# A change to a kernel

A Trainium2 kernel in Tile. Each change is traced through the code before it is run; then its result is given, and at the end why.

## The reference

~~~python
import jax, jax.numpy as jnp
from jax import lax
import numpy as np
D_MODEL = 1024
BATCH = 1
SEQ = 2048
DEPTH = 1
MIX_W = D_MODEL
POOL_W = MIX_W // 2
POOL_GROUPS = 4
POOL_GC = POOL_W // POOL_GROUPS
POOL_WINDOWS = (2, 4, 8, 16)
RWKV_C = MIX_W - POOL_W
HEAD_N = 64
N_HEAD = RWKV_C // HEAD_N
DECAY_LORA = 64
ICLR_LORA = 64
GATE_LORA = 128
SHIFT_COLS = 3 * RWKV_C + DECAY_LORA + ICLR_LORA + GATE_LORA
IN_COLS = POOL_W + SHIFT_COLS
D_FF = ((8 * D_MODEL // 3 + 255) // 256) * 256
RMS_EPS = 1e-6
GN_EPS = 64e-5
kernel_name = "hybrid_pool_rwkv7_adaln_block"
def _rmsnorm(x, g):
    xf = x.astype(jnp.float32)
    y = xf * lax.rsqrt(jnp.mean(xf * xf, axis=-1, keepdims=True) + RMS_EPS)
    return (y * g.astype(jnp.float32)).astype(x.dtype)
def _modulate(h, shift, scale):
    return h * (1.0 + scale[:, None, :]) + shift[:, None, :]
def _token_shift(z):
    return jnp.pad(z, ((0, 0), (1, 0), (0, 0)))[:, :-1]
def _pool_mixer(u, pool_w, pool_scale):
    B, T, _ = u.shape
    uf = u.astype(jnp.float32).reshape(B, T, POOL_GROUPS, POOL_GC)
    cs = jnp.cumsum(uf, axis=1)
    t = jnp.arange(T)
    pooled = []
    for gi, w in enumerate(POOL_WINDOWS):
        csg = cs[:, :, gi]
        prev = jnp.pad(csg, ((0, 0), (w, 0), (0, 0)))[:, :T]
        cnt = jnp.minimum(t + 1, w).astype(jnp.float32)[None, :, None]
        pooled.append((csg - prev) / cnt)
    d = (jnp.stack(pooled, axis=2) - uf).astype(u.dtype)
    y = jnp.einsum('btgc,gcd->btgd', d, pool_w).reshape(B, T, POOL_W)
    return y * pool_scale
def _rwkv7_step(S, inp):
    r, w, k, v, a_vec, b_vec = inp
    sa = jnp.einsum('bhij,bhj->bhi', S, a_vec)
    S = S * w[:, :, None, :] + sa[..., None] * b_vec[:, :, None, :] + v[..., None] * k[:, :, None, :]
    y = jnp.einsum('bhij,bhj->bhi', S, r)
    return S, y
def _rwkv7_mixer(z, w0, w_decay_up, a0, w_iclr_up, w_gate_up, k_k, k_a, r_k, lnx_w, lnx_b):
    B, T, _ = z.shape
    f32 = jnp.float32
    cuts = np.cumsum([RWKV_C, RWKV_C, RWKV_C, DECAY_LORA, ICLR_LORA])
    r, k, v, xw, xa, xg = jnp.split(z, [int(i) for i in cuts], axis=-1)
    w_log = -jax.nn.softplus(-(w0 + jnp.tanh(xw) @ w_decay_up)) - 0.5
    decay = jnp.exp(-jnp.exp(w_log.astype(f32)))
    a = jax.nn.sigmoid(a0 + xa @ w_iclr_up)
    g = jax.nn.sigmoid(xg) @ w_gate_up
    heads = lambda t_: t_.astype(f32).reshape(B, T, N_HEAD, HEAD_N)
    kk = heads(k * k_k)
    kk = kk / jnp.maximum(jnp.sqrt(jnp.sum(kk * kk, axis=-1, keepdims=True)), 1e-12)
    k = k * (1.0 + (a - 1.0) * k_a)
    rh, kh, vh, wh, ah = heads(r), heads(k), heads(v), heads(decay), heads(a)
    tm = lambda t_: jnp.moveaxis(t_, 1, 0)
    S0 = jnp.zeros((B, N_HEAD, HEAD_N, HEAD_N), f32)
    _, y = lax.scan(_rwkv7_step, S0, (tm(rh), tm(wh), tm(kh), tm(vh), tm(-kk), tm(kk * ah)))
    y = jnp.moveaxis(y, 0, 1)
    mu = jnp.mean(y, axis=-1, keepdims=True)
    var = jnp.mean(jnp.square(y - mu), axis=-1, keepdims=True)
    yn = ((y - mu) * lax.rsqrt(var + GN_EPS)).reshape(B, T, RWKV_C) * lnx_w + lnx_b
    bonus = jnp.sum(rh * kh * r_k.astype(f32).reshape(N_HEAD, HEAD_N), axis=-1, keepdims=True) * vh
    out = (yn + bonus.reshape(B, T, RWKV_C)) * g
    return out.astype(z.dtype)
def setup_inputs(seed: int = 0) -> dict:
    key = jax.random.key(seed)
    ks = iter(jax.random.split(key, 32))
    f32 = jnp.float32
    nrm = lambda shape, s: jax.random.normal(next(ks), shape, f32) * s
    uni = lambda shape, lo, hi: jax.random.uniform(next(ks), shape, f32, lo, hi)
    L, D, C = DEPTH, D_MODEL, RWKV_C
    return {
        "x": nrm((BATCH, SEQ, D), 1.0),
        "c": nrm((BATCH, D), 1.0),
        "ada_w": nrm((L, D, 6 * D), D ** -0.5),
        "ada_b": nrm((L, 6 * D), 0.02),
        "norm1_g": 1.0 + nrm((L, D), 0.02),
        "w_in": nrm((L, D, IN_COLS), D ** -0.5),
        "mu_shift": uni((L, SHIFT_COLS), 0.05, 0.95),
        "pool_w": nrm((L, POOL_GROUPS, POOL_GC, POOL_GC), POOL_GC ** -0.5),
        "pool_scale": 1.0 + nrm((L, POOL_W), 0.1),
        "w0": uni((L, C), -6.0, -1.0),
        "w_decay_up": nrm((L, DECAY_LORA, C), 0.5 * DECAY_LORA ** -0.5),
        "a0": nrm((L, C), 0.1),
        "w_iclr_up": nrm((L, ICLR_LORA, C), 0.5 * ICLR_LORA ** -0.5),
        "w_gate_up": nrm((L, GATE_LORA, C), GATE_LORA ** -0.5),
        "k_k": 0.85 + nrm((L, C), 0.02),
        "k_a": 1.0 + nrm((L, C), 0.02),
        "r_k": nrm((L, C), 0.1),
        "lnx_w": 1.0 + nrm((L, C), 0.02),
        "lnx_b": nrm((L, C), 0.02),
        "w_out": nrm((L, MIX_W, D), MIX_W ** -0.5),
        "norm2_g": 1.0 + nrm((L, D), 0.02),
        "w_ffn_gu": nrm((L, D, 2 * D_FF), D ** -0.5),
        "w_ffn_down": nrm((L, D_FF, D), D_FF ** -0.5),
        "final_g": 1.0 + nrm((D,), 0.02),
    }
def reference(x, c, ada_w, ada_b, norm1_g, w_in, mu_shift, pool_w, pool_scale, w0, w_decay_up, a0,
              w_iclr_up, w_gate_up, k_k, k_a, r_k, lnx_w, lnx_b, w_out, norm2_g, w_ffn_gu,
              w_ffn_down, final_g):
    c_act = jax.nn.silu(c)
    for i in range(DEPTH):
        mod = c_act @ ada_w[i] + ada_b[i]
        sh1, sc1, g1, sh2, sc2, g2 = jnp.split(mod, 6, axis=-1)
        h = _modulate(_rmsnorm(x, norm1_g[i]), sh1, sc1)
        z = h @ w_in[i]
        u_pool = z[..., :POOL_W]
        zr = z[..., POOL_W:]
        zr = zr + (_token_shift(zr) - zr) * mu_shift[i]
        y_pool = _pool_mixer(u_pool, pool_w[i], pool_scale[i])
        y_rwkv = _rwkv7_mixer(zr, w0[i], w_decay_up[i], a0[i], w_iclr_up[i], w_gate_up[i],
                              k_k[i], k_a[i], r_k[i], lnx_w[i], lnx_b[i])
        mix = jnp.concatenate([y_pool, y_rwkv], axis=-1) @ w_out[i]
        x = x + g1[:, None, :] * mix
        h2 = _modulate(_rmsnorm(x, norm2_g[i]), sh2, sc2)
        gate, up = jnp.split(h2 @ w_ffn_gu[i], 2, axis=-1)
        x = x + g2[:, None, :] * ((jax.nn.silu(gate) * up) @ w_ffn_down[i])
    return _rmsnorm(x, final_g)
_drawn_inputs = setup_inputs
def setup_inputs(seed=0):
    import zlib
    import numpy as np
    out = dict(_drawn_inputs(seed))
    spreads = {}
    factors = {'norm1_g': 4.846,
     'w_decay_up': 10.176,
     'a0': 5.698,
     'k_a': 3.525,
     'lnx_w': 200.0,
     'lnx_b': 200.0,
     'norm2_g': 20.513,
     'final_g': 24.374,
     'pool_scale': 6.029,
     'k_k': 64.0}
    for name, (base, spread) in spreads.items():
        noise = np.random.default_rng([zlib.crc32(name.encode()), seed]).standard_normal(out[name].shape)
        drawn = base * np.exp(spread * noise) if base else spread * noise
        out[name] = __import__('jax').numpy.asarray(drawn.astype(out[name].dtype))
    for name, factor in factors.items():
        out[name] = (out[name] * factor).astype(out[name].dtype)
    return out
~~~

## The kernel

This version passes the check below. Parts that the changes do not touch are left out, as marked.

~~~python
import math
import concourse.bass as bass
import concourse.tile as tile
from concourse import mybir
F32 = mybir.dt.float32
F32R = mybir.dt.float32r
AF = mybir.ActivationFunctionType
ALU = mybir.AluOpType
PSUM = bass.MemoryType.PSUM
DRAM = bass.MemoryType.DRAM
D = 1024
T = 2048
KT = D // 128
TB = 512
NB = T // TB
CH = 64
NC = TB // CH
FT = 22
NZ = 18
WINS = (2, 4, 8, 16)
DEC = -0.5 * math.exp(-0.5)
COLS = {}
# ... lines 23 to 29 left out
NCOLS = _o
CONSTS = {}
# ... lines 32 to 35 left out
NCONST = _o
OUT_PLAN = (
# ... lines 38 to 43 left out
OUT_ORDER = [o for step in OUT_PLAN for o in step]
def build(tc, io):
    nc = tc.nc
    V, S, G, P, Q = nc.vector, nc.scalar, nc.gpsimd, nc.tensor, nc.sync
    dram = tc.alloc_tile_pool(name="dram", bufs=1, space=DRAM)
    keep = tc.alloc_tile_pool(name="keep", bufs=1)
    wp = tc.alloc_tile_pool(name="wp", bufs=1)
    col = keep.tile([128, NCOLS], F32, name="col")
    Q.dma_start(col, io["cols"])
    cst = keep.tile([128, NCONST], F32, name="cst")
    Q.dma_start(cst, io["consts"])
    def C(n):
        o, w = CONSTS[n]
        return cst[:, o : o + w]
    def K(n, i=None):
        o, w = COLS[n]
        return col[:, o : o + w] if i is None else col[:, o + i : o + i + 1]
    ident = C("id")
    one1 = keep.tile([128, 1], F32, name="one1")
    G.memset(one1, 1.0)
    sums = keep.tile([128, 3, 128], F32R, name="sums")
    raw = wp.tile([128, 8, 128], F32, tag="wraw", bufs=3, name="sums0")
# ... lines 66 to 68 left out
    bd, cmat, ones = (sums[:, i, :] for i in range(3))
    dAR = [dram.tile([NC, 128, 4, 128], F32, name=f"dAR{b}") for b in range(NB)]
    dBH = [dram.tile([NC, 128, 4, 128], F32, name=f"dBH{b}") for b in range(NB)]
    dGM = [dram.tile([NC, 128, 4, 2, 128], F32, name=f"dGM{b}") for b in range(NB)]
    dN = [dram.tile([128, 32, 32], F32, name=f"dN{b}") for b in range(NB)]
    dV = dram.tile([128, 4, 64 + T], F32, name="dV")
    dBV = [dram.tile([128, 4, TB], F32, name=f"dBV{b}") for b in range(NB)]
    dG = [dram.tile([128, 4, TB], F32, name=f"dG{b}") for b in range(NB)]
    dPM = [dram.tile([128, 4, TB], F32, name=f"dPM{b}") for b in range(NB)]
    dX2 = [dram.tile([128, KT, TB], F32, name=f"dX2{b}") for b in range(NB)]
    pcs = keep.tile([128, NB * NC, 4], F32, name="pcs")
    def wload(src, n=8):
        raw = wp.tile([128, 8, 128], F32, tag="wraw", bufs=3, name="wraw")
        Q.dma_start(raw[:, :n, :], src)
        return raw
    def wsplit(raw, n=8):
        hi = wp.tile([128, 8, 128], F32R, tag="whi", bufs=2, name="whi")
        lo = wp.tile([128, 8, 128], F32R, tag="wlo", bufs=2, name="wlo")
        S.copy(hi[:, :n, :], raw[:, :n, :])
        V.tensor_tensor(lo[:, :n, :], raw[:, :n, :], hi[:, :n, :].bitcast(F32), op=ALU.subtract)
        return hi, lo
# ... lines 90 to 107 left out
    def mm3(ps, w, x, start, stop):
        P.matmul(ps, w[0], x[0], start=start, stop=False)
        P.matmul(ps, w[0], x[1], start=False, stop=False)
        P.matmul(ps, w[1], x[0], start=False, stop=stop)
    def mm2(ps, w, x):
        P.matmul(ps, w, x[0], start=True, stop=False)
        P.matmul(ps, w, x[1], start=False, stop=True)
    def parts(pool, tag, src, bufs, n=TB, eng=None):
        hi = pool.tile([128, n], F32R, tag=tag, name="hi", bufs=bufs)
        lo = pool.tile([128, n], F32R, tag=tag, name="lo", bufs=bufs)
        S.copy(hi, src)
        (eng or V).tensor_tensor(lo, src, hi.bitcast(F32), op=ALU.subtract)
        return hi, lo
    eps = keep.tile([128, 2], F32, name="eps")
    G.memset(eps[:, 0:1], 1e-6)
    G.memset(eps[:, 1:2], 64e-5)
    cact = keep.tile([128, 8], F32, name="cact")
    th8 = keep.tile([128, 8], F32, name="th8")
# ... lines 126 to 128 left out
    omm = keep.tile([128, 14], F32, name="omm")
    V.tensor_scalar(omm, K("mu"), -1.0, 1.0, op0=ALU.mult, op1=ALU.add)
    halves = keep.tile([128, 16], F32, name="halves")
# ... lines 132 to 136 left out
    mod = keep.tile([128, 48], F32, name="mod")
    gs = keep.tile([128, 16], F32, name="gs")
    G1, G2 = gs[:, 0:8], gs[:, 8:16]
    def ada_steps(acc, psum, ptag, pbufs, j, tile_of):
        for k in range(KT):
            w = tile_of(k)
            if k == 0:
                V.tensor_scalar(acc, w, cact[:, k : k + 1], None, op0=ALU.mult)
            else:
                V.scalar_tensor_tensor(acc, w, cact[:, k : k + 1], acc, op0=ALU.mult, op1=ALU.add)
            yield
        ps = psum.tile([128, TB], F32, tag=ptag, name="ada", bufs=pbufs)
        for m in range(8):
            P.matmul(ps[:, m : m + 1], acc[:, m * 128 : m * 128 + 128], one1, start=True, stop=True)
        V.tensor_tensor(mod[:, 8 * j : 8 * j + 8], ps[:, 0:8], K("ab")[:, 8 * j : 8 * j + 8], op=ALU.add)
    def rms_scale(pool, psum, ptag, pbufs, xs):
        acc = pool.tile([128, TB], F32, tag="acc", name="acc", bufs=1)
        for k in range(KT):
            if k == 0:
                S.square(acc, xs[k])
            else:
                sq = pool.tile([128, TB], F32, tag="nt", name="sq", bufs=2)
                S.square(sq, xs[k])
                G.tensor_tensor(acc, acc, sq, op=ALU.add)
        ps = psum.tile([128, TB], F32, tag=ptag, name="ms", bufs=pbufs)
        mm2(ps, ones, parts(pool, "hl2", acc, 2))
        rs = pool.tile([128, TB], F32, tag="rs", name="rs", bufs=1)
        S.activation(rs, ps, AF.Ln, bias=eps[:, 0:1], scale=1.0 / D)
        S.activation(rs, rs, AF.Exp, scale=-0.5)
        return rs
    def norm(xs, rs, gain):
        for k in range(KT):
            V.scalar_tensor_tensor(xs[k], xs[k], gain[:, k : k + 1], rs, op0=ALU.mult, op1=ALU.mult)
    def split(xs, shift, hh, hl):
        for k in range(KT):
            sh = shift[:, k : k + 1]
            S.activation(hh[:, k, :], xs[k], AF.Identity, bias=sh)
            V.scalar_tensor_tensor(hl[:, k, :], xs[k], sh, hh[:, k, :].bitcast(F32), op0=ALU.add, op1=ALU.subtract)
    def invert(pool, N):
        W = pool.tile([128, 32, 32], F32, name="W", bufs=1)
        G.memset(W, 0.0)
        G.memset(W.rearrange("p a b -> p (a b)")[:, 0:1024:33], 1.0)
        for t in range(31, 0, -1):
            n = 32 - t
            tmp = pool.tile([128, 256], F32, tag="itmp", name="itmp", bufs=2)
            tv = tmp[:, : t * n].rearrange("p (s c) -> p s c", c=n)
            V.tensor_tensor(
                tv,
                N[:, t, 0:t].unsqueeze(2).to_broadcast([128, t, n]),
                W[:, t, t:32].unsqueeze(1).to_broadcast([128, t, n]),
                op=ALU.mult,
            )
            V.tensor_tensor(W[:, 0:t, t:32], W[:, 0:t, t:32], tv, op=ALU.add)
        return W
    p0 = tc.alloc_tile_pool(name="p0", bufs=1, reuse_waits="tile")
    ps0 = tc.alloc_tile_pool(name="ps0", bufs=1, space=PSUM)
    def load_x(b):
        xs = []
        for k in range(KT):
            xt = p0.tile([128, TB], F32, tag="xt", name="xt", bufs=8)
            Q.dma_start(xt, io["xT"][k, :, b * TB : (b + 1) * TB])
            xs.append(xt)
        return xs
    def ada_first(j, tags):
        acc = p0.tile([128, 1024], F32, tag="W", name="aacc", bufs=1)
        big = []
        for i, tag in enumerate(tags):
            t = p0.tile([128, 4, 1024], F32, tag=tag, name="adaw")
            for k in range(4):
                Q.dma_start(t[:, k, :], io["ada"][j, 4 * i + k].rearrange("p a b -> p (a b)"))
            big.append(t)
        return ada_steps(acc, ps0, "lo", 2, j, lambda k: big[k // 4][:, k % 4, :])
    first = ada_first(1, ("hh", "hl"))
    xs = load_x(0)
    for _ in first:
        pass
    V.scalar_tensor_tensor(G1, mod[:, 8:16], 1.0, K("n1"), op0=ALU.add, op1=ALU.mult)
    first = ada_first(0, ("gm", "hh"))
    rs = rms_scale(p0, ps0, "lo", 2, xs)
    norm(xs, rs, G1)
    for _ in first:
        pass
    def ada_rest():
        for j in (2, 3, 4, 5):
            acc = p0.tile([128, 1024], F32, tag="W", name="aacc", bufs=1)
            yield from ada_steps(acc, ps0, "lo", 2, j, lambda k: wload(io["ada"][j, k]).rearrange("p a b -> p (a b)"))
        V.scalar_tensor_tensor(G2, mod[:, 32:40], 1.0, K("n2"), op0=ALU.add, op1=ALU.mult)
    rest = ada_rest()
    zv = p0.tile([128, 4, 64], F32, tag="tmp", name="zv", bufs=5)
    G.memset(zv, 0.0)
    Q.dma_start(dV[:, :, 0:64], zv)
    lw = wload(io["lora"]).rearrange("p a b -> p (a b)")
    lwh, lwl = parts(p0, "lw", lw, 2, n=1024)
    pw = p0.tile([128, 4, 128], F32, tag="tmp", name="pw", bufs=5)
    Q.dma_start(pw, io["poolw"])
    pwh, pwl = parts(p0, "pw", pw.rearrange("p a b -> p (a b)"), 2)
    carry = [p0.tile([128, 16], F32, name=f"carry{i}") for i in range(2)]
    halo = [p0.tile([128, 4, 16], F32, name=f"halo{i}") for i in range(2)]
    G.memset(carry[0], 0.0)
    G.memset(halo[0], 0.0)
    gmask = C("gm").unsqueeze(1).to_broadcast([128, 4, 128])
    for b in range(NB):
        hh = p0.tile([128, KT, TB], F32R, name="hh")
        hl = p0.tile([128, KT, TB], F32R, name="hl")
        split(xs, mod[:, 0:8], hh, hl)
        def project(ct):
            w = next(stream)
            ps = ps0.tile([128, TB], F32, tag="mm", name="z", bufs=4)
            for k in range(KT):
                mm3(ps, (w[0][:, k, :], w[1][:, k, :]), (hh[:, k, :], hl[:, k, :]), k == 0, k == KT - 1)
            if b >= 2:
                next(rest, None)
            return ps
        def tmp_tile(name):
            return p0.tile([128, TB], F32, tag="tmp", name=name, bufs=5)
        def small_psum(name):
            return ps0.tile([128, TB], F32, tag="lo", name=name, bufs=2)
        def shifted(ct, tag, bufs=1):
            j = ct - 4
            ps = project(ct)
            t1 = tmp_tile("t1")
            S.activation(t1, ps, AF.Copy, scale=omm[:, j : j + 1])
            z = p0.tile([128, TB], F32, tag=tag, name=tag, bufs=bufs)
            prev, new = carry[b % 2], carry[(b + 1) % 2]
            V.scalar_tensor_tensor(z[:, 1:TB], ps[:, 0 : TB - 1], K("mu", j), t1[:, 1:TB], op0=ALU.mult, op1=ALU.add)
            V.scalar_tensor_tensor(z[:, 0:1], prev[:, j : j + 1], K("mu", j), t1[:, 0:1], op0=ALU.mult, op1=ALU.add)
            V.tensor_copy(new[:, j : j + 1], ps[:, TB - 1 : TB])
            return z
        ds = []
        def pool_out(g):
            pm = small_psum("pm")
            c0 = slice(g * 128, g * 128 + 128)
            mm3(pm, (pwh[:, c0], pwl[:, c0]), ds[g], True, True)
            yp = tmp_tile("yp")
            S.activation(yp, pm, AF.Copy, scale=K("ps", g))
            Q.dma_start(dPM[b][:, g, :], yp)
        def pool_mixer():
            for g in range(4):
                w = WINS[g]
                ps = project(g)
                ub = p0.tile([128, 16 + TB], F32, name="ub", bufs=2)
                G.tensor_copy(ub[:, 0:16], halo[b % 2][:, g, :])
                S.copy(ub[:, 16:], ps)
                G.tensor_copy(halo[(b + 1) % 2][:, g, :], ub[:, TB : TB + 16])
                cur = ub
                s = 1
                while s < w:
                    nxt = p0.tile([128, 16 + TB], F32, tag="ua", name="ua", bufs=2)
                    lo = 2 * s - 1
                    G.tensor_tensor(nxt[:, lo:], cur[:, lo:], cur[:, lo - s : 16 + TB - s], op=ALU.add)
                    cur, s = nxt, 2 * s
                d = tmp_tile("d")
                V.scalar_tensor_tensor(d, cur[:, 16:], 1.0 / w, ub[:, 16:], op0=ALU.mult, op1=ALU.subtract)
                if b == 0:
                    ic = C("ic")[:, 16 * g : 16 * g + 16]
                    V.tensor_tensor(d[:, 0:16], cur[:, 16:32], ic, op=ALU.mult)
                    V.tensor_tensor(d[:, 0:16], d[:, 0:16], ub[:, 16:32], op=ALU.subtract)
                if g:
                    pool_out(g - 1)
                ds.append(parts(p0, "dp", d, 4))
            pool_out(3)
        if b + 1 < NB:
            pool_mixer()
        xwa = shifted(16, "zv_", 2)
        xg = shifted(17, "zr", 2)
        S.activation(xwa[0:64, :], xwa[0:64, :], AF.Tanh)
        lah, lal = parts(p0, "la", xwa, 2)
        S.activation(xg, xg, AF.Tanh, scale=0.5)
        V.tensor_scalar(xg, xg, 0.5, 0.5, op0=ALU.mult, op1=ALU.add)
        lgh, lgl = parts(p0, "lg", xg, 2)
        if b + 1 < NB:
            xs = load_x(b + 1)
            rs = rms_scale(p0, ps0, "lo", 2, xs)
            norm(xs, rs, G1)
        N = p0.tile([128, 32, 32], F32, name="N")
        for ct in range(4):
# ... lines 313 to 317 left out
            c1 = slice(512 + ct * 128, 512 + ct * 128 + 128)
            pd = small_psum("pd")
            mm3(pd, (lwh[0:64, c0], lwl[0:64, c0]), (lah[0:64, :], lal[0:64, :]), True, True)
            thd = p0.tile([128, TB], F32, tag="tm2", name="thd", bufs=4)
            S.activation(thd, pd, AF.Tanh, bias=w0h[:, ct : ct + 1], scale=0.5)
            pa = small_psum("pa")
            mm3(pa, (lwh[64:128, c0], lwl[64:128, c0]), (lah[64:128, :], lal[64:128, :]), True, True)
            tha = p0.tile([128, TB], F32, tag="tm2", name="tha", bufs=4)
            S.activation(tha, pa, AF.Tanh, bias=a0h[:, ct : ct + 1], scale=0.5)
            pg = small_psum("pg")
            mm3(pg, (lwh[:, c1], lwl[:, c1]), (lgh, lgl), True, True)
            gt = tmp_tile("gt")
            S.copy(gt, pg)
            Q.dma_start(dG[b][:, ct, :], gt)
            sq = tmp_tile("sqk")
            S.activation(sq, zk, AF.Square, scale=K("kk", ct))
            pn = small_psum("pn")
            mm2(pn, bd, parts(p0, "hl2", sq, 2, eng=G))
            rn = p0.tile([128, TB], F32, tag="tm2", name="rn", bufs=4)
            V.tensor_scalar(rn, pn, 1e-24, None, op0=ALU.max)
# ... lines 338 to 340 left out
            cum = p0.tile([128, TB], F32, tag="tm2", name="cum", bufs=4)
            V.tensor_tensor_scan(cum, C("sm"), thd, 0.0, op0=ALU.mult, op1=ALU.add)
            cum3 = cum.rearrange("p (c t) -> p c t", t=CH)
            pp = p0.tile([128, NC, CH + 1], F32, name="pp")
            G.memset(pp[:, :, 0:1], 1.0)
            S.activation(pp[:, :, 1 : CH + 1], cum3, AF.Exp, scale=DEC)
            pi = p0.tile([128, NC, CH], F32, name="pi")
            S.activation(pi, cum3, AF.Exp, scale=-DEC)
            G.tensor_copy(pcs[:, b * NC : (b + 1) * NC, ct : ct + 1], pp[:, :, CH : CH + 1])
            kn = p0.tile([128, TB], F32, name="kn")
            V.scalar_tensor_tensor(kn, zk, K("kk", ct), rn, op0=ALU.mult, op1=ALU.mult)
            kn3 = kn.rearrange("p (c t) -> p c t", t=CH)
            ar = p0.tile([128, NC, 2, CH], F32, tag="ar", name="ar")
            bk = p0.tile([128, NC, 2, CH], F32, tag="bk", name="bk")
# ... lines 355 to 358 left out
            q = p0.tile([128, TB], F32, name="q")
# ... lines 360 to 365 left out
            bh = p0.tile([128, NC, 128], F32, name="bh")
            G.tensor_tensor(bh, bk2, pp[:, :, CH : CH + 1].to_broadcast([128, NC, 128]), op=ALU.mult)
            Q.dma_start(dBH[b][:, :, ct, :].rearrange("c p t -> p c t"), bh)
            V.scalar_tensor_tensor(q, zr, K("rk", ct), q, op0=ALU.mult, op1=ALU.mult)
            pb = small_psum("pb")
            mm2(pb, bd, parts(p0, "hl2", q, 2, eng=G))
            bv = tmp_tile("bv")
            V.tensor_tensor(bv, pb, zvv, op=ALU.mult)
            Q.dma_start(dBV[b][:, ct, :], bv)
            if ct % 2 == 0:
                gm = p0.tile([128, 2, NC, 2, 128], F32, name="gm")
            for hf in range(2):
                for par in range(2):
                    ps = ps0.tile([128, 4, 128], F32, tag="gr", name="gr", bufs=2)
                    r = slice(64 * par, 64 * par + 64)
                    for c in range(4):
                        P.matmul(ps[:, c, :], bk2[r, 4 * hf + c, :], ar2[r, 4 * hf + c, :], start=True, stop=True)
                    V.tensor_tensor(gm[:, ct % 2, 4 * hf : 4 * hf + 4, par, :], ps, gmask, op=ALU.mult)
            Q.dma_start(
                dGM[b][:, :, ct].rearrange("c p a t -> p c (a t)"), gm[:, ct % 2].rearrange("p c a t -> p c (a t)")
            )
            if ct % 2 == 1:
                g5 = gm.rearrange("p x c a t -> p (x c a) t")
                for bi in range(2):
                    q0 = 64 * bi + 32 * (ct // 2)
                    r = slice(32 * bi, 32 * bi + 32)
                    V.transpose(N[q0 : q0 + 32, :, :], g5[r, :, r].rearrange("p u t -> p t u"))
        if b + 1 == NB:
            pool_mixer()
        if b == 0:
            Q.dma_start(dN[0], invert(p0, N))
        else:
            Q.dma_start(dN[b], N)
    for _ in rest:
        pass
    ps0.release()
    p0.release()
    p1 = tc.alloc_tile_pool(name="p1", bufs=2, reuse_waits="tile")
    ps1 = tc.alloc_tile_pool(name="ps1", bufs=1, space=PSUM, reuse_waits="tile")
    Sb = [p1.tile([128, 4, 128], F32, name=f"Sb{i}", bufs=1) for i in range(2)]
    G.memset(Sb[0], 0.0)
    G.memset(Sb[1], 0.0)
    MT = [p1.tile([64, 4, NC, 2, 64], F32, name=f"MT{i}", bufs=1) for i in range(2)]
    for m in MT:
        G.memset(m[32:64].rearrange("p a c h t -> p (a c h) t")[:, :, 0:32], 0.0)
    def diagonals(b):
        N = p1.tile([128, 32, 32], F32, name="N1", bufs=1)
        Q.dma_start(N, dN[b])
        W = invert(p1, N) if b else N
        mt = MT[b % 2]
        mu = mt.rearrange("p a c h t -> p (a c h) t")
        m11 = p1.tile([32, 4, NC, 2, 32], F32, name="m11", bufs=1)
        mm = m11.rearrange("p a c h t -> p (a c h) t")
        for g in range(2):
            us = slice(32 * g, 32 * g + 32)
            for bi in range(2):
                q0 = 64 * bi + 32 * g
                r = slice(32 * bi, 32 * bi + 32)
                V.transpose(mu[r, us, r].rearrange("p u c -> p c u"), W[q0 : q0 + 32].rearrange("p s c -> p c s"))
            V.transpose(mm[:, us, :].rearrange("p u j -> p j u"), W[32 * g : 32 * g + 32])
        return mt, m11
    def chunk(b, c, mt, m11, yh, yl):
        cc = b * NC + c
        sb, sn = Sb[cc % 2], Sb[(cc + 1) % 2]
        g = p1.tile([128, 8, 128], F32, tag="cg", name="cg", bufs=3)
        Q.dma_start(g, dGM[b][c].rearrange("p x a t -> p (x a) t"))
        a = p1.tile([128, 4, 128], F32, tag="car", name="car")
        Q.dma_start(a, dAR[b][c])
        bh = p1.tile([128, 4, 128], F32, tag="cbh", name="cbh")
        Q.dma_start(bh, dBH[b][c])
        v = p1.tile([128, 4, 128], F32, tag="cv", name="cv")
        Q.dma_start(v, dV[:, :, cc * CH : cc * CH + 128])
        qs = p1.tile([64, 8, 32], F32, tag="qs", name="qs")
        ps = ps1.tile([128, 8, 32], F32, tag="gr", name="pq", bufs=1)
# ... lines 440 to 442 left out
        ps = ps1.tile([128, 8, 32], F32, tag="gr", name="pq2", bufs=1)
# ... lines 444 to 446 left out
        uv = p1.tile([128, 8, 64], F32, tag="uv", name="uv")
        ps = ps1.tile([128, 4, 128], F32, tag="tr", name="trv")
# ... lines 449 to 451 left out
        bt = p1.tile([128, 8, 64], F32, tag="bt", name="bt")
        ps = ps1.tile([128, 4, 128], F32, tag="tr", name="trb")
# ... lines 454 to 456 left out
        pss = p1.tile([128, 4, 64], F32, tag="pss", name="pss")
# ... lines 458 to 460 left out
        px = ps1.tile([64, 8, 64], F32, tag="px", name="px")
# ... lines 462 to 468 left out
        xx = p1.tile([64, 8, 64], F32, tag="xx", name="xx")
        S.copy(xx, px)
        pu = ps1.tile([128, 8, 64], F32, tag="us", name="pu")
# ... lines 472 to 474 left out
        pn = ps1.tile([128, 4, 64], F32, tag="us", name="pn")
# ... lines 476 to 481 left out
        py = ps1.tile([128, 4, 64], F32, tag="py", name="py")
# ... lines 483 to 487 left out
        t = slice(c % 4 * CH, c % 4 * CH + CH)
        S.copy(yh[:, :, t], py)
        V.tensor_tensor(yl[:, :, t], py, yh[:, :, t].bitcast(F32), op=ALU.subtract)
    HB = TB // 2
    HB = TB // 2
    def into(hi, lo, t):
        S.copy(hi, t)
        V.tensor_tensor(lo, t, hi.bitcast(F32), op=ALU.subtract)
    def mixer_norm(b, hf, yh, yl, mh, ml):
        cols = slice(hf * HB, hf * HB + HB)
        def t1(name):
            return p1.tile([128, HB], F32, tag="t1", name=name, bufs=8)
        for ct in range(4):
            bv = t1("bv1")
            Q.dma_start(bv, dBV[b][:, ct, cols])
            gg = t1("gg")
            Q.dma_start(gg, dG[b][:, ct, cols])
            pc = ps1.tile([128, HB], F32, tag="gn", name="pc", bufs=1)
            mm2(pc, cmat, (yh[:, ct, :], yl[:, ct, :]))
            ce = t1("ce")
            S.copy(ce, pc)
            sq = t1("sq1")
            S.square(sq, pc)
            pv = ps1.tile([128, HB], F32, tag="gn", name="pv", bufs=1)
            mm2(pv, bd, parts(p1, "hl2", sq, 4, n=HB))
            S.activation(sq, pv, AF.Ln, bias=eps[:, 1:2], scale=1.0 / 64)
            S.activation(sq, sq, AF.Exp, scale=-0.5)
            V.tensor_tensor(ce, ce, sq, op=ALU.mult)
            V.tensor_scalar(ce, ce, K("lw", ct), K("lb", ct), op0=ALU.mult, op1=ALU.add)
            V.tensor_tensor(ce, ce, bv, op=ALU.add)
            V.tensor_tensor(ce, ce, gg, op=ALU.mult)
            into(mh[:, ct, cols], ml[:, ct, cols], ce)
    rwkv_part = {}
    def out_proj(part, lo, hi):
        b, lo, hi = lo // TB, lo % TB, (hi - 1) % TB + 1
        if part:
            mh, ml = rwkv_part[b]
        else:
            mh = p1.tile([128, 4, TB], F32R, tag="mph", name="mph", bufs=1)
            ml = p1.tile([128, 4, TB], F32R, tag="mpl", name="mpl", bufs=1)
            for g in range(4):
                t = p1.tile([128, TB], F32, tag="xr", name="pm", bufs=4)
                Q.dma_start(t, dPM[b][:, g, :])
                into(mh[:, g, :], ml[:, g, :], t)
        for m in range(KT):
            w = next(stream)
            xr = p1.tile([128, TB], F32, tag="xr", name="xr", bufs=4)
            Q.dma_start(xr[:, lo:hi], dX2[b][:, m, lo:hi] if part else io["xT"][m, :, b * TB + lo : b * TB + hi])
            ps = ps1.tile([128, TB], F32, tag="mm", name="po", bufs=2)
            for k in range(4):
                mm3(ps[:, lo:hi], (w[0][:, k, :], w[1][:, k, :]), (mh[:, k, lo:hi], ml[:, k, lo:hi]), k == 0, k == 3)
            V.scalar_tensor_tensor(
                xr[:, lo:hi], ps[:, lo:hi], mod[:, 16 + m : 17 + m], xr[:, lo:hi], op0=ALU.mult, op1=ALU.add
            )
            Q.dma_start(dX2[b][:, m, lo:hi], xr[:, lo:hi])
    nxt = diagonals(0)
    for b in range(NB):
        inv = nxt
        for hf in range(2):
            yh = p1.tile([128, 4, HB], F32R, tag="yh", name="yh", bufs=3)
            yl = p1.tile([128, 4, HB], F32R, tag="yl", name="yl", bufs=3)
            for c in range(4 * hf, 4 * hf + 4):
                chunk(b, c, *inv, yh, yl)
            if hf == 0:
                mh = p1.tile([128, 4, TB], F32R, tag="mh", name="mh", bufs=1)
                ml = p1.tile([128, 4, TB], F32R, tag="ml", name="ml", bufs=1)
                rwkv_part[b] = mh, ml
                if b:
                    out_proj(*OUT_PLAN[b][0])
            mixer_norm(b, hf, yh, yl, mh, ml)
        if b + 1 < NB:
            nxt = diagonals(b + 1)
        for o in OUT_PLAN[b][1 if b else 0 :]:
            out_proj(*o)
    for o in OUT_PLAN[NB]:
        out_proj(*o)
    ps1.release()
    p1.release()
    p2 = tc.alloc_tile_pool(name="p2", bufs=2, reuse_waits="tile")
    ps2 = tc.alloc_tile_pool(name="ps2", bufs=1, space=PSUM, reuse_waits="tile")
    def load_x2(b):
        xs = []
        for k in range(KT):
            t = p2.tile([128, TB], F32, tag="x2t", name="x2t", bufs=8)
            Q.dma_start(t, dX2[b][:, k, :])
            xs.append(t)
        rs = rms_scale(p2, ps2, "ms", 2, xs)
        norm(xs, rs, G2)
        return xs
    xs = load_x2(0)
    for b in range(NB):
        h2h = p2.tile([128, KT, TB], F32R, tag="h2h", name="h2h", bufs=1)
        h2l = p2.tile([128, KT, TB], F32R, tag="h2l", name="h2l", bufs=1)
        split(xs, mod[:, 24:32], h2h, h2l)
        ah = p2.tile([128, FT, TB], F32R, tag="ah", name="ah", bufs=1)
        al = p2.tile([128, FT, TB], F32R, tag="al", name="al", bufs=1)
        for f in range(FT):
            pp = []
            for half in range(2):
                w = next(stream)
                ps = ps2.tile([128, TB], F32, tag="gu", name="gu", bufs=4)
                for k in range(KT):
                    mm3(ps, (w[0][:, k, :], w[1][:, k, :]), (h2h[:, k, :], h2l[:, k, :]), k == 0, k == KT - 1)
                pp.append(ps)
            th = p2.tile([128, TB], F32, tag="th", name="th")
            S.activation(th, pp[0], AF.Tanh, scale=0.5)
            V.scalar_tensor_tensor(th, th, 1.0, pp[0], op0=ALU.add, op1=ALU.mult)
            V.scalar_tensor_tensor(th, th, 0.5, pp[1], op0=ALU.mult, op1=ALU.mult)
            S.copy(ah[:, f, :], th)
            V.tensor_tensor(al[:, f, :], th, ah[:, f, :].bitcast(F32), op=ALU.subtract)
        if b + 1 < NB:
            xs = load_x2(b + 1)
        x3 = []
        for m in range(KT):
            ps = ps2.tile([128, TB], F32, tag="dn", name="dn", bufs=2)
            for f0 in range(0, FT, 8):
                n = min(8, FT - f0)
                w = next(stream)
                for i in range(n):
                    f = f0 + i
                    mm3(ps, (w[0][:, i, :], w[1][:, i, :]), (ah[:, f, :], al[:, f, :]), f == 0, f == FT - 1)
            xr = p2.tile([128, TB], F32, tag="xr2", name="xr2")
            Q.dma_start(xr, dX2[b][:, m, :])
            o = p2.tile([128, TB], F32, tag="x3", name="x3", bufs=8)
            V.scalar_tensor_tensor(o, ps, mod[:, 40 + m : 41 + m], xr, op0=ALU.mult, op1=ALU.add)
            x3.append(o)
        rs = rms_scale(p2, ps2, "ms", 2, x3)
        for m in range(KT):
            S.activation(x3[m], x3[m], AF.Copy, scale=K("fg", m))
            (G if m % 3 == 2 else V).tensor_tensor(x3[m], x3[m], rs, op=ALU.mult)
            Q.dma_start(io["outT"][m, :, b * TB : (b + 1) * TB], x3[m])
    ps2.release()
    p2.release()
    wp.release()
    keep.release()
    dram.release()
def layouts(i):
    import numpy as np
    f = np.float32
    def cols(a, n):
        return np.asarray(a, f).reshape(n, 128).T
    w_in = np.asarray(i["w_in"], f)[0].reshape(KT, 128, NZ, 128).transpose(2, 1, 0, 3)
    w_gu = np.asarray(i["w_ffn_gu"], f)[0].reshape(KT, 128, 2 * FT, 128).transpose(2, 1, 0, 3)
    w_out = np.asarray(i["w_out"], f)[0].reshape(KT, 128, KT, 128).transpose(2, 1, 0, 3)
    w_dn = np.asarray(i["w_ffn_down"], f)[0].reshape(FT, 128, KT, 128).transpose(2, 1, 0, 3)
    ada = np.asarray(i["ada_w"], f)[0].reshape(KT, 128, 6, 8, 128).transpose(2, 0, 1, 3, 4)
    lora = np.concatenate(
        [
# ... lines 636 to 639 left out
    )
    parts = [
        ("c", i["c"]), ("n1", i["norm1_g"]), ("n2", i["norm2_g"]), ("fg", i["final_g"]), ("ab", i["ada_b"]),
        ("mu", i["mu_shift"]), ("ps", i["pool_scale"]), ("w0", i["w0"]), ("a0", i["a0"]), ("kk", i["k_k"]),
        ("ka", i["k_a"]), ("rk", i["r_k"]), ("lw", i["lnx_w"]), ("lb", i["lnx_b"]),
    ]
    allcols = np.concatenate([cols(a, COLS[n][1]) for n, a in parts], axis=1)
    s = np.arange(128)
    t = np.arange(128)
# ... lines 649 to 657 left out
    )
    return {
        "xT": np.asarray(i["x"], f)[0].T.reshape(KT, 128, T),
        "ada": ada, "cols": allcols, "consts": consts, "sums": np.stack([blk, eye - blk / f(64)], axis=1),
         "w_in": w_in, "w_out": w_out, "w_gu": w_gu, "w_dn": w_dn,
        "lora": lora.reshape(128, 8, 128), "poolw": np.asarray(i["pool_w"], f)[0].transpose(1, 0, 2),
    }
def kernel(**inputs):
    import numpy as np
    import concourse.bacc as bacc
    from concourse.bass_utils import run_bass_kernel_spmd
    arrays = {k: np.ascontiguousarray(v, dtype=np.float32) for k, v in layouts(inputs).items()}
    nc = bacc.Bacc("TRN2", target_bir_lowering=False, num_devices=1)
    io = {k: nc.dram_tensor(k, a.shape, F32, kind="ExternalInput").ap() for k, a in arrays.items()}
    io["outT"] = nc.dram_tensor("outT", (KT, 128, T), F32, kind="ExternalOutput").ap()
    with tile.TileContext(nc, schedule_with_timeline_sim=True) as tc:
        build(tc, io)
    r = run_bass_kernel_spmd(nc, [arrays], core_ids=[0])
    return np.ascontiguousarray(np.asarray(r.results[0]["outT"]).reshape(D, T).T).reshape(1, T, D)
~~~

## The check

Each version is built for the chip and then run in the instruction-level simulator with its race detector on. The run must end, and the outputs must be finite and agree with the reference within bounds. A version can fail by a data race, a semaphore race, a deadlock, NaN or inf, wrong values, a read of memory that it has not written, or a refusal by the build. The simulator fills memory that was never written with NaN and refuses most reads of bytes that still belong to an earlier tile. Tile gives a tile its slot at its first write; tiles of one tag take their slots in the order in which the code first writes them, while other ready work may be reordered; a deadlock over slots is found when the kernel is built. The race detector takes semaphore waits and drains, with what follows from them, as order. Queue order serves between TensorE's matmuls and transposes, except in the row-tile case below; on another engine it does not order a compute instruction's write after an earlier compute instruction's read, whatever the distance. It also counts as data races, when nothing orders them, two engines on one PSUM bank and 32-partition quadrant, reads included; two matmuls from different row tiles of one tiling mode into one bank and quadrant; and two Pool instructions in which different Q7 cores both read or both write the same 16 partitions, the cores being counted from each operand's start partition. A wait on an engine's compute instruction covers its earlier compute instructions. Most reads of SBUF or PSUM bytes last written under another tensor's name are refused, padding included.

## Change 1, to the kernel above

~~~diff
--- before.py
+++ after.py
@@ -189,7 +189,10 @@
             V.tensor_tensor(W[:, 0:t, t:32], W[:, 0:t, t:32], tv, op=ALU.add)
         return W
     p0 = tc.alloc_tile_pool(name="p0", bufs=1, reuse_waits="tile")
+    r0 = tc.alloc_tile_pool(name="r0", bufs=1, side="right", reuse_waits="tile")
     ps0 = tc.alloc_tile_pool(name="ps0", bufs=1, space=PSUM)
+    psr = tc.alloc_tile_pool(name="psr", bufs=1, side="right", space=PSUM)
+    turn = [0]
     def load_x(b):
         xs = []
         for k in range(KT):
@@ -201,7 +204,7 @@
         acc = p0.tile([128, 1024], F32, tag="W", name="aacc", bufs=1)
         big = []
         for i, tag in enumerate(tags):
-            t = p0.tile([128, 4, 1024], F32, tag=tag, name="adaw")
+            t = (p0 if tag == "gm" else r0).tile([128, 4, 1024], F32, tag=tag, name="adaw")
             for k in range(4):
                 Q.dma_start(t[:, k, :], io["ada"][j, 4 * i + k].rearrange("p a b -> p (a b)"))
             big.append(t)
@@ -222,33 +225,35 @@
             yield from ada_steps(acc, ps0, "lo", 2, j, lambda k: wload(io["ada"][j, k]).rearrange("p a b -> p (a b)"))
         V.scalar_tensor_tensor(G2, mod[:, 32:40], 1.0, K("n2"), op0=ALU.add, op1=ALU.mult)
     rest = ada_rest()
-    zv = p0.tile([128, 4, 64], F32, tag="tmp", name="zv", bufs=5)
+    zv = p0.tile([128, 4, 64], F32, tag="tmp", name="zv", bufs=4)
     G.memset(zv, 0.0)
     Q.dma_start(dV[:, :, 0:64], zv)
     lw = wload(io["lora"]).rearrange("p a b -> p (a b)")
     lwh, lwl = parts(p0, "lw", lw, 2, n=1024)
-    pw = p0.tile([128, 4, 128], F32, tag="tmp", name="pw", bufs=5)
+    pw = r0.tile([128, 4, 128], F32, tag="d", name="pw", bufs=3)
     Q.dma_start(pw, io["poolw"])
-    pwh, pwl = parts(p0, "pw", pw.rearrange("p a b -> p (a b)"), 2)
+    pwh, pwl = parts(r0, "pw", pw.rearrange("p a b -> p (a b)"), 2)
     carry = [p0.tile([128, 16], F32, name=f"carry{i}") for i in range(2)]
-    halo = [p0.tile([128, 4, 16], F32, name=f"halo{i}") for i in range(2)]
+    halo = [r0.tile([128, 4, 16], F32, name=f"halo{i}") for i in range(2)]
     G.memset(carry[0], 0.0)
     G.memset(halo[0], 0.0)
     gmask = C("gm").unsqueeze(1).to_broadcast([128, 4, 128])
     for b in range(NB):
-        hh = p0.tile([128, KT, TB], F32R, name="hh")
-        hl = p0.tile([128, KT, TB], F32R, name="hl")
+        hh = r0.tile([128, KT, TB], F32R, name="hh")
+        hl = r0.tile([128, KT, TB], F32R, name="hl")
         split(xs, mod[:, 0:8], hh, hl)
         def project(ct):
             w = next(stream)
-            ps = ps0.tile([128, TB], F32, tag="mm", name="z", bufs=4)
+            turn[0] += 1
+            pool, tag = (psr, "mm") if ct < 4 or turn[0] % 2 else (ps0, "z")
+            ps = pool.tile([128, TB], F32, tag=tag, name="z", bufs=2)
             for k in range(KT):
                 mm3(ps, (w[0][:, k, :], w[1][:, k, :]), (hh[:, k, :], hl[:, k, :]), k == 0, k == KT - 1)
             if b >= 2:
                 next(rest, None)
             return ps
         def tmp_tile(name):
-            return p0.tile([128, TB], F32, tag="tmp", name=name, bufs=5)
+            return p0.tile([128, TB], F32, tag="tmp", name=name, bufs=4)
         def small_psum(name):
             return ps0.tile([128, TB], F32, tag="lo", name=name, bufs=2)
         def shifted(ct, tag, bufs=1):
@@ -264,28 +269,28 @@
             return z
         ds = []
         def pool_out(g):
-            pm = small_psum("pm")
+            pm = psr.tile([128, TB], F32, tag="mm", name="pm", bufs=2)
             c0 = slice(g * 128, g * 128 + 128)
             mm3(pm, (pwh[:, c0], pwl[:, c0]), ds[g], True, True)
-            yp = tmp_tile("yp")
+            yp = r0.tile([128, TB], F32, tag="d", name="yp", bufs=3)
             S.activation(yp, pm, AF.Copy, scale=K("ps", g))
             Q.dma_start(dPM[b][:, g, :], yp)
         def pool_mixer():
             for g in range(4):
                 w = WINS[g]
                 ps = project(g)
-                ub = p0.tile([128, 16 + TB], F32, name="ub", bufs=2)
+                ub = r0.tile([128, 16 + TB], F32, name="ub", bufs=2)
                 G.tensor_copy(ub[:, 0:16], halo[b % 2][:, g, :])
                 S.copy(ub[:, 16:], ps)
                 G.tensor_copy(halo[(b + 1) % 2][:, g, :], ub[:, TB : TB + 16])
                 cur = ub
                 s = 1
                 while s < w:
-                    nxt = p0.tile([128, 16 + TB], F32, tag="ua", name="ua", bufs=2)
+                    nxt = r0.tile([128, 16 + TB], F32, tag="ua", name="ua", bufs=2)
                     lo = 2 * s - 1
                     G.tensor_tensor(nxt[:, lo:], cur[:, lo:], cur[:, lo - s : 16 + TB - s], op=ALU.add)
                     cur, s = nxt, 2 * s
-                d = tmp_tile("d")
+                d = r0.tile([128, TB], F32, tag="d", name="d", bufs=3)
                 V.scalar_tensor_tensor(d, cur[:, 16:], 1.0 / w, ub[:, 16:], op0=ALU.mult, op1=ALU.subtract)
                 if b == 0:
                     ic = C("ic")[:, 16 * g : 16 * g + 16]
@@ -293,10 +298,12 @@
                     V.tensor_tensor(d[:, 0:16], d[:, 0:16], ub[:, 16:32], op=ALU.subtract)
                 if g:
                     pool_out(g - 1)
-                ds.append(parts(p0, "dp", d, 4))
+                ds.append(parts(r0, "dp", d, 2))
             pool_out(3)
         if b + 1 < NB:
             pool_mixer()
+        else:
+            last_pool_mixer = pool_mixer
         xwa = shifted(16, "zv_", 2)
         xg = shifted(17, "zr", 2)
         S.activation(xwa[0:64, :], xwa[0:64, :], AF.Tanh)
@@ -390,8 +397,6 @@
                     q0 = 64 * bi + 32 * (ct // 2)
                     r = slice(32 * bi, 32 * bi + 32)
                     V.transpose(N[q0 : q0 + 32, :, :], g5[r, :, r].rearrange("p u t -> p t u"))
-        if b + 1 == NB:
-            pool_mixer()
         if b == 0:
             Q.dma_start(dN[0], invert(p0, N))
         else:
@@ -402,6 +407,7 @@
     p0.release()
     p1 = tc.alloc_tile_pool(name="p1", bufs=2, reuse_waits="tile")
     ps1 = tc.alloc_tile_pool(name="ps1", bufs=1, space=PSUM, reuse_waits="tile")
+    box = {}
     Sb = [p1.tile([128, 4, 128], F32, name=f"Sb{i}", bufs=1) for i in range(2)]
     G.memset(Sb[0], 0.0)
     G.memset(Sb[1], 0.0)
@@ -496,7 +502,7 @@
     def mixer_norm(b, hf, yh, yl, mh, ml):
         cols = slice(hf * HB, hf * HB + HB)
         def t1(name):
-            return p1.tile([128, HB], F32, tag="t1", name=name, bufs=8)
+            return box["q"].tile([128, HB], F32, tag="t1", name=name, bufs=8)
         for ct in range(4):
             bv = t1("bv1")
             Q.dma_start(bv, dBV[b][:, ct, cols])
@@ -509,7 +515,7 @@
             sq = t1("sq1")
             S.square(sq, pc)
             pv = ps1.tile([128, HB], F32, tag="gn", name="pv", bufs=1)
-            mm2(pv, bd, parts(p1, "hl2", sq, 4, n=HB))
+            mm2(pv, bd, parts(box["q"], "hl2", sq, 4, n=HB))
             S.activation(sq, pv, AF.Ln, bias=eps[:, 1:2], scale=1.0 / 64)
             S.activation(sq, sq, AF.Exp, scale=-0.5)
             V.tensor_tensor(ce, ce, sq, op=ALU.mult)
@@ -523,17 +529,17 @@
         if part:
             mh, ml = rwkv_part[b]
         else:
-            mh = p1.tile([128, 4, TB], F32R, tag="mph", name="mph", bufs=1)
-            ml = p1.tile([128, 4, TB], F32R, tag="mpl", name="mpl", bufs=1)
+            mh = box["q"].tile([128, 4, TB], F32R, tag="mph", name="mph", bufs=1)
+            ml = box["q"].tile([128, 4, TB], F32R, tag="mpl", name="mpl", bufs=1)
             for g in range(4):
-                t = p1.tile([128, TB], F32, tag="xr", name="pm", bufs=4)
+                t = box["q"].tile([128, TB], F32, tag="xr", name="pm", bufs=4)
                 Q.dma_start(t, dPM[b][:, g, :])
                 into(mh[:, g, :], ml[:, g, :], t)
         for m in range(KT):
             w = next(stream)
-            xr = p1.tile([128, TB], F32, tag="xr", name="xr", bufs=4)
+            xr = box["q"].tile([128, TB], F32, tag="xr", name="xr", bufs=4)
             Q.dma_start(xr[:, lo:hi], dX2[b][:, m, lo:hi] if part else io["xT"][m, :, b * TB + lo : b * TB + hi])
-            ps = ps1.tile([128, TB], F32, tag="mm", name="po", bufs=2)
+            ps = psr.tile([128, TB], F32, tag="mm", name="po", bufs=2)
             for k in range(4):
                 mm3(ps[:, lo:hi], (w[0][:, k, :], w[1][:, k, :]), (mh[:, k, lo:hi], ml[:, k, lo:hi]), k == 0, k == 3)
             V.scalar_tensor_tensor(
@@ -544,23 +550,25 @@
     for b in range(NB):
         inv = nxt
         for hf in range(2):
-            yh = p1.tile([128, 4, HB], F32R, tag="yh", name="yh", bufs=3)
-            yl = p1.tile([128, 4, HB], F32R, tag="yl", name="yl", bufs=3)
+            yh = p1.tile([128, 4, HB], F32R, tag="yh", name="yh")
+            yl = p1.tile([128, 4, HB], F32R, tag="yl", name="yl")
             for c in range(4 * hf, 4 * hf + 4):
                 chunk(b, c, *inv, yh, yl)
+            if b == 0 and hf == 0:
+                last_pool_mixer()
+                r0.release()
+                r1 = box["q"] = tc.alloc_tile_pool(name="r1", bufs=1, side="right", reuse_waits="tile")
             if hf == 0:
-                mh = p1.tile([128, 4, TB], F32R, tag="mh", name="mh", bufs=1)
-                ml = p1.tile([128, 4, TB], F32R, tag="ml", name="ml", bufs=1)
+                mh = r1.tile([128, 4, TB], F32R, tag="mh", name="mh", bufs=1)
+                ml = r1.tile([128, 4, TB], F32R, tag="ml", name="ml", bufs=1)
                 rwkv_part[b] = mh, ml
                 if b:
                     out_proj(*OUT_PLAN[b][0])
             mixer_norm(b, hf, yh, yl, mh, ml)
         if b + 1 < NB:
             nxt = diagonals(b + 1)
-        for o in OUT_PLAN[b][1 if b else 0 :]:
-            out_proj(*o)
-    for o in OUT_PLAN[NB]:
-        out_proj(*o)
+            for o in OUT_PLAN[b][1 if b else 0 :]:
+                out_proj(*o)
     ps1.release()
     p1.release()
     p2 = tc.alloc_tile_pool(name="p2", bufs=2, reuse_waits="tile")
@@ -575,12 +583,16 @@
         norm(xs, rs, G2)
         return xs
     xs = load_x2(0)
+    for o in OUT_PLAN[NB - 1][1:] + OUT_PLAN[NB]:
+        out_proj(*o)
+    r1.release()
+    r2 = tc.alloc_tile_pool(name="r2", bufs=1, side="right", reuse_waits="tile")
     for b in range(NB):
         h2h = p2.tile([128, KT, TB], F32R, tag="h2h", name="h2h", bufs=1)
         h2l = p2.tile([128, KT, TB], F32R, tag="h2l", name="h2l", bufs=1)
         split(xs, mod[:, 24:32], h2h, h2l)
-        ah = p2.tile([128, FT, TB], F32R, tag="ah", name="ah", bufs=1)
-        al = p2.tile([128, FT, TB], F32R, tag="al", name="al", bufs=1)
+        ah = r2.tile([128, FT, TB], F32R, tag="ah", name="ah", bufs=1)
+        al = r2.tile([128, FT, TB], F32R, tag="al", name="al", bufs=1)
         for f in range(FT):
             pp = []
             for half in range(2):
@@ -589,7 +601,7 @@
                 for k in range(KT):
                     mm3(ps, (w[0][:, k, :], w[1][:, k, :]), (h2h[:, k, :], h2l[:, k, :]), k == 0, k == KT - 1)
                 pp.append(ps)
-            th = p2.tile([128, TB], F32, tag="th", name="th")
+            th = r2.tile([128, TB], F32, tag="th", name="th", bufs=2)
             S.activation(th, pp[0], AF.Tanh, scale=0.5)
             V.scalar_tensor_tensor(th, th, 1.0, pp[0], op0=ALU.add, op1=ALU.mult)
             V.scalar_tensor_tensor(th, th, 0.5, pp[1], op0=ALU.mult, op1=ALU.mult)
@@ -599,16 +611,16 @@
             xs = load_x2(b + 1)
         x3 = []
         for m in range(KT):
-            ps = ps2.tile([128, TB], F32, tag="dn", name="dn", bufs=2)
+            ps = psr.tile([128, TB], F32, tag="mm", name="dn", bufs=2)
             for f0 in range(0, FT, 8):
                 n = min(8, FT - f0)
                 w = next(stream)
                 for i in range(n):
                     f = f0 + i
                     mm3(ps, (w[0][:, i, :], w[1][:, i, :]), (ah[:, f, :], al[:, f, :]), f == 0, f == FT - 1)
-            xr = p2.tile([128, TB], F32, tag="xr2", name="xr2")
+            xr = r2.tile([128, TB], F32, tag="xr2", name="xr2", bufs=2)
             Q.dma_start(xr, dX2[b][:, m, :])
-            o = p2.tile([128, TB], F32, tag="x3", name="x3", bufs=8)
+            o = r2.tile([128, TB], F32, tag="x3", name="x3", bufs=8)
             V.scalar_tensor_tensor(o, ps, mod[:, 40 + m : 41 + m], xr, op0=ALU.mult, op1=ALU.add)
             x3.append(o)
         rs = rms_scale(p2, ps2, "ms", 2, x3)
@@ -617,6 +629,8 @@
             (G if m % 3 == 2 else V).tensor_tensor(x3[m], x3[m], rs, op=ALU.mult)
             Q.dma_start(io["outT"][m, :, b * TB : (b + 1) * TB], x3[m])
     ps2.release()
+    psr.release()
+    r2.release()
     p2.release()
     wp.release()
     keep.release()
~~~

### Trace

1. The diff, hunk by hunk.
 - New pools `r0` (right side, SBUF) and `psr` (right side, PSUM), and a counter `turn`.
 - `ada_first`: tags "hh" and "hl" go to `r0`, "gm" stays in `p0`.
 - `zv` and `tmp_tile` drop to bufs=4. `pw`, `yp` and `d` move to `r0` tag "d" with bufs=3. `pwh/pwl`, `halo`, `hh`, `hl`, `ub`, `ua` and "dp" (4 to 2) also move to `r0`.
 - `project` takes PSUM from `psr` "mm" or `ps0` "z", 2 each. `pm` comes from `psr`.
 - For b == 3 the pool mixer is kept as `last_pool_mixer`, and the call after the `ct` loop is gone.
 - `box["q"]` supplies the `t1`, "hl2", "mph", "mpl" and "xr" tiles. "po" moves to `psr`. "yh"/"yl" drop to the pool's 2.
 - Inside the second `for b in range(NB)`, at b == 0 and hf == 0, `last_pool_mixer()` runs, `r0` is released and `r1` is opened.
 - The last output projections run after `load_x2(0)`. `r1` gives way to `r2`, which holds "ah", "al", "th", "xr2" and "x3". "dn" moves to `psr`. Releases are added.

2. PSUM banks. Phase 0: `ps0` has z 2, lo 2, gr 2 = 6, and `psr` has 2, total 8. Phase 1: gr, tr, px, us, py and gn are 6, plus 2 = 8. Phase 2: ms 2, gu 4, plus 2 = 8. A partition has 8 banks, so each phase fits exactly.

3. SBUF in phase 0. Before: tmp 5 x 2 KiB + dp 4 x 2 KiB = 18 KiB. After: tmp 8 + d 6 + dp 4 = 18 KiB. Everything else only changes pool, so the sum is that of the passing code.

4. SBUF in phase 1 while `r0` lives, in KiB. `p1`: Sb 4, MT 2 x 16 = 32, N1 4, W 4, itmp 2, m11 8, cg 12, car, cbh and cv 12, qs 2, uv 4, bt 4, pss 2, xx 4, yh and yl 16, about 110. `r0`: hh and hl 32, d 6, pw 4, halo 0.5, ub and ua 8.25, dp 4, about 55. `wp` is 28 and `keep` some 8. That makes about 201 of 208, outside the 5 KiB margin. Phase 1 with `r1`: 8 + 4 + 16 + 8 + 16 = 52, less than `r0`. Phase 2: `p2` about 60, and `r2` 88 + 4 + 4 + 16 = 112, or 172 in all, plus 36 = 208?

5. The phase 2 figure needs bytes. `p2`: x2t 16384, acc 2048, nt 4096, hl2 4096, rs 2048, h2h 16384, h2l 16384 = 61440. `r2`: ah and al 90112, th 4096, xr2 4096, x3 16384 = 114688. `wp` 28672. The sum is 204800, and about 208 KiB is about 212,800, leaving about 8,000 for `keep`. The old `p2` held exactly the same tiles (x2t, acc, nt, hl2, rs, h2h, h2l, ah, al, th, xr2, x3), with the same counts. So the phase 2 sum has not grown, and the exact `keep` size cannot decide it.

6. Does "dp" with bufs=2 stall? `parts` takes both slots for g = 0. At g = 1, `pool_out(0)` reads `ds[0]` before `parts` is called for g = 1, and after g = 3 `pool_out(3)` reads last. The slots are freed by matmuls already written. For "d" with 3 slots: d1, yp0, d2, yp1 and so on; each is consumed by its parts or DMA before its slot is needed. `psr` "mm": z(g), then pm(g-1), 2 slots, and z(g) is read by `S.copy` before z(g+1). No slot cycle appears.

7. "yh" with two slots: half h's tiles are read by `mixer_norm` for half h before half h+2 writes them. For b = 1, hf = 0 the order is chunks, `out_proj`, `mixer_norm`, so nothing waits on a later instruction. Closed.

8. Engines: the moved tiles keep their instructions. No GpSimd operand enters PSUM; `G.tensor_copy` still reads `halo` and `ub` in SBUF. The Trainium skill's "PSUM — Partial Sum Buffer" forbids GpSimd there, and nothing in the diff crosses that.

9. The weight stream. For b = 3 the pool weights were drawn after ct 0..3, before any output weights. `chunk` is partly left out, but its inputs are chunk tiles and it is passed no stream tile. The first printed `next(stream)` afterwards is the one in `last_pool_mixer`, so the draw order holds. `next(rest, None)` is missed on those four calls, yet `for _ in rest` had drained the generator.

10. Which block does the postponed mixer work on? `pool_mixer`, `project` and `pool_out` take no argument; each uses `b` from the scope of `build`:
 `G.tensor_copy(ub[:, 0:16], halo[b % 2][:, g, :])`
 `if b == 0:` with the `ic` correction
 `Q.dma_start(dPM[b][:, g, :], yp)`
 Python closures look up the variable at call time. Is there a separate `b` in phase 1? The loop `for b in range(NB)` after `nxt = diagonals(0)` stands in `build` itself, so it rebinds the same variable.

11. Run by hand. The phase 0 loop ends with b = 3, and `last_pool_mixer` is stored. Phase 1 sets b = 0, runs chunks 0..3, then calls it under `if b == 0 and hf == 0`. All its reads of `b` give 0. `hh`, `hl` and `ds` are still those of block 3, since no later line rebinds them.
 - `halo[0]` is read. Its last writer was b = 1, where (1+1) % 2 = 0. Block 3 needs `halo[1]`, written by b = 2.
 - The start-of-sequence counts `ic` are applied to tokens 1536..1551.
 - The four DMAs for g = 0..3 go to `dPM[0]`, over block 0's correct result.

12. Who writes `dPM[3]`? `dPM` has one writer, the line in `pool_out`. Phase 0 calls `pool_mixer` for b = 0, 1 and 2 only (`if b + 1 < NB`). The postponed call writes `dPM[0]`. So all four slices of `dPM[3]` stay unwritten.

13. Who reads it? `out_proj` with part 0 has its own local `b = lo // TB` and does `Q.dma_start(t, dPM[b][:, g, :])`. `OUT_PLAN` is left out, but the output needs the pool part of all four blocks, and part 1 reads from `dX2[b]` what part 0 stored there. Block 3 therefore reads `dPM[3]`, a DRAM tile with no write under its name. This does not depend on the schedule.

14. The wrong data in `dPM[0]` would also spoil block 0 wherever its part 0 projection reads after the postponed call, and `out_proj` is first called after it. Those values are finite, and are second to the unwritten read.

15. Weighing. Space, banks and slots close. The certain fault is the late-bound `b`: `dPM[3]` is read without any write, and `dPM[0]` holds block 3's data. The unwritten read should be reported ahead of any comparison of values. NaN from the fill or plain wrong values are the lesser alternatives. The forecast is a failure by reading memory never written.

Verdict before the run: it reads memory that it has not written, or goes out of bounds (chance of passing: 3 in 100).

### Result

The version produced NaN or inf.

~~~text
NonfiniteError: dPM3_102 has 65536 nan elements, 100%
~~~

## Trying a fix

Steps 10 to 13 found this fault. `dPM3_102` is `dPM[3]`, which step 12 leaves unwritten. The 65536 NaN elements, 100%, are one 128 x 512 slice from step 13's read. The block number must be bound when the helpers are defined.

~~~diff
--- before.py
+++ after.py
@@ -243,5 +243,5 @@
         hl = r0.tile([128, KT, TB], F32R, name="hl")
         split(xs, mod[:, 0:8], hh, hl)
-        def project(ct):
+        def project(ct, b=b):
             w = next(stream)
             turn[0] += 1
@@ -269,5 +269,5 @@
             return z
         ds = []
-        def pool_out(g):
+        def pool_out(g, b=b):
             pm = psr.tile([128, TB], F32, tag="mm", name="pm", bufs=2)
             c0 = slice(g * 128, g * 128 + 128)
@@ -276,5 +276,5 @@
             S.activation(yp, pm, AF.Copy, scale=K("ps", g))
             Q.dma_start(dPM[b][:, g, :], yp)
-        def pool_mixer():
+        def pool_mixer(b=b):
             for g in range(4):
                 w = WINS[g]
~~~

The stored mixer now keeps b = 3: it reads `halo[1]`, skips the `ic` correction and writes all four slices of `dPM[3]`, leaving `dPM[0]` alone. `project` meets an exhausted `rest`, which gives None. No tile, slot or bank count changes, and the failing version already got through the build. The remaining risk is a value or order fault in the late projections over the left-out `OUT_PLAN`, hidden by the NaN. A pass is likely. Chance of passing: 90 in 100.

The patched version passed the check.

The pass confirms the late-bound `b` as the fault, and the patch cures it while keeping the postponed call. The patched version was not run on a chip. The try's "must be bound when the helpers are defined" is too strong: a block number passed at the call would serve as well. The `project` hunk, which no run tested alone, changes no value: `rest` is drained by then, and `b` serves only `next(rest, None)`.

## Why change 1 failed

The deciding rule is Python's late binding: a nested function looks up a variable of the enclosing scope when it is called, not when it is defined or stored. It comes from the language and the printed code.

Before the change, `pool_mixer()` was called inside the phase 0 loop, while `b` was still 3.

A chip would be harmed (not run): by the code, block 3 takes whatever DRAM holds, and block 0's pool result is overwritten.

The trace in hindsight. The forecast was right about the event, a read of `dPM[3]` that nothing wrote. The run reported it through the NaN fill, so step 15's ranking of NaN among "the lesser alternatives" is a miss. Steps 10 to 13 decided it: the rebinding of `b`, the missing writer and the reader. Step 10's "take no argument" is loose: `project` takes `ct` and `pool_out` takes `g`, but none of the three takes a block number.

Step 4's "`keep` some 8" is a guess, since the column counts are left out. Step 9 rests partly on the left-out stream, and step 13 on the left-out `OUT_PLAN`; the message confirms that block 3 is read.

The run got past the build, which settles the space doubts of steps 4 and 5 for this version. The wrong data of step 14, block 3's in `dPM[0]` with the wrong halo and counts, has the same cause, and by the code the patched version no longer produces it. Its pass also bears out the draw order of step 9.

To carry over. When a change postpones the call of a nested function, check every variable of an enclosing scope that it reads for a rebinding before the new call, a later loop's variable included. Then list which block's buffer each call writes, and look for the block that is left without a writer.
